# A change to a kernel

A Trainium2 kernel in raw Bass. Each change is traced through the code before it is run; then its result is given, and at the end why.

## The inputs

From the reference program:

~~~python
D_MODEL = 1024
BATCH = 1
SEQ = 1024
DEPTH = 2
SSM_WIDTH = D_MODEL // 2
SSM_GROUP = 16
SSM_GROUPS = SSM_WIDTH // SSM_GROUP
SSM_STATE = 64
DT_MIN = 1e-3
DT_MAX = 1e-1
N_HEADS = 8
QK_NOPE = 64
QK_ROPE = 32
QK_DIM = QK_NOPE + QK_ROPE
V_DIM = 64
Q_LORA = 256
KV_LORA = 128
ROPE_BASE = 10000.0
Q_BLOCK = 128
D_FF = -(-8 * D_MODEL // (3 * 256)) * 256
N_MOD = 6
EPS = 1e-6
IN_SIZES = (SSM_WIDTH, Q_LORA, KV_LORA, QK_ROPE, D_MODEL, D_MODEL)
IN_COLS = SSM_WIDTH + Q_LORA + KV_LORA + QK_ROPE + 2 * D_MODEL
kernel_name = "hybrid_s5_mla_adaln_trunk"
~~~

The reference program's inputs, by name, type and shape:

~~~text
x: float32 [1, 1024, 1024]
c: float32 [1, 1024]
positions: int32 [1, 1024]
w_ada: float32 [2, 1024, 6144]
b_ada: float32 [2, 6144]
norm1_g: float32 [2, 1024]
w_in: float32 [2, 1024, 2976]
ssm_a_re: float32 [2, 32, 64]
ssm_a_im: float32 [2, 32, 64]
ssm_log_dt: float32 [2, 32]
ssm_b_re: float32 [2, 32, 64, 16]
ssm_b_im: float32 [2, 32, 64, 16]
ssm_c_re: float32 [2, 32, 16, 64]
ssm_c_im: float32 [2, 32, 16, 64]
ssm_d: float32 [2, 512]
w_glu: float32 [2, 512, 512]
b_glu: float32 [2, 512]
w_a_out: float32 [2, 512, 1024]
q_norm_g: float32 [2, 256]
w_uq: float32 [2, 256, 768]
kv_norm_g: float32 [2, 128]
w_uk: float32 [2, 128, 512]
w_uv: float32 [2, 128, 512]
w_b_out: float32 [2, 512, 1024]
w_out: float32 [2, 1024, 1024]
norm2_g: float32 [2, 1024]
w_gate: float32 [2, 1024, 2816]
w_up: float32 [2, 1024, 2816]
w_down: float32 [2, 2816, 1024]
final_g: float32 [1024]
~~~

## The kernel

This version passes the check below. Parts that the changes do not touch are left out, as marked.

~~~python
from contextlib import ExitStack
import math
import numpy as np
import concourse.bass as bass
from concourse import mybir
from concourse.alu_op_type import AluOpType as ALU
ACT = mybir.ActivationFunctionType
F32 = mybir.dt.float32
F32R = mybir.dt.float32r
BF16 = mybir.dt.bfloat16
I32 = mybir.dt.int32
P = 128
# ... lines 13 to 21 left out
SSM_GROUP, SSM_STATE = 16, 64
# ... lines 23 to 27 left out
    def __init__(self, sem, per_layer, before=0):
        self.sem, self.per_layer, self.before = sem, per_layer, before
# ... lines 30 to 48 left out
def column_rows(c, b_ada, norm1_g, norm2_g, b_glu, q_norm_g, kv_norm_g, final_g):
    rows = np.zeros((P, b_ada.shape[0], ROWS), np.float32)
    for first, v in ((ROW_B_ADA, b_ada), (ROW_N1, norm1_g), (ROW_N2, norm2_g), (ROW_BGLU, b_glu), (ROW_QN, q_norm_g),
                     (ROW_KVN, kv_norm_g), (ROW_C, c), (ROW_FG, final_g[None])):
        n = v.shape[1] // P
        rows[:, :, first:first + n] = v.reshape(v.shape[0], n, P).transpose(2, 0, 1)
    return rows
# ... lines 56 to 67 left out
def trunk(nc, x, c, positions, pos_q, row_consts, state_space, rope_const, w_ada, w_in, w_glu, w_a_out, w_uq, w_uk, w_uv,
# ... lines 69 to 72 left out
    TT = SEQ // P
    HALF = SEQ // 2
    SSM = w_glu.shape[1]
    G, N_STATE, M = SSM // SSM_GROUP, SSM_STATE, SSM_GROUP
# ... lines 77 to 80 left out
    PAIRS = HEADS // 2
    FT = w_gate.shape[2] // P
    SPLIT = (0, SSM, SSM + Q_LORA, SSM + Q_LORA + KV_LORA, SSM + Q_LORA + KV_LORA + QK_ROPE)
    assert (D, SEQ, SSM, G, N_STATE, M, Q_LORA, KV_LORA, HEADS) == (1024, 1024, 512, 32, 64, 16, 256, 128, 8)
    assert CH * M == P and FT % 2 == 0
# ... lines 86 to 90 left out
    Y_ORDER = (0, 2, 1, 3)
# ... lines 92 to 112 left out
    u_dram = nc.dram_tensor("u_scratch", (G, M, CH, NC), F32, kind="Internal").ap()
    y_dram = nc.dram_tensor("y_scratch", (G, M, CH, NC), F32, kind="Internal").ap()
# ... lines 115 to 119 left out
    with ctx:
# ... lines 121 to 155 left out
        s5p = sb("s5p", [P, 4 * G * M + 4 * G])
        b_st, b_sw, c_st, c_sw = (s5p[:, n * G * M:(n + 1) * G * M].rearrange("p (g m) -> p g m", m=M) for n in range(4))
        a_t = s5p[:, 4 * G * M:4 * G * M + 2 * G].rearrange("p (i g) -> p i g", i=2)
        d_t, ldt = (s5p[:, 4 * G * M + n * G:4 * G * M + (n + 1) * G] for n in (2, 3))
# ... lines 160 to 208 left out
        o_un = sb("o_un", [P, SEQ])
# ... lines 210 to 217 left out
        c_n = sb("c_n", [P, G, M])
# ... lines 219 to 224 left out
        toe = sb("toe", [P, 2, CH, M, 4])
# ... lines 226 to 231 left out
        toe_col = sb("toe_col", [P, M, 4])
        assert where[0] <= zero + 148 * K
        where[0] = tables_at
        m_1 = sb("m_1", [P, 2, 4, CH, M])
        be = sb("be", [P, 2, 4, CH, M])
        m_tmp = sb("m_tmp", [P, 2, 4, CH, M])
# ... lines 238 to 240 left out
        d_col = sb("d_col", [P, G, M])
        toe_g = sb("toe_g", [P, 4, CH, M])
        assert where[0] <= tables_at + 24 * K
        place(8)
        yt = sb("yt", [P, 4, SEQ])
        y_lo_a = sb("y_lo_a", [P, 2, SEQ], F32R)
        place(32)
        y_hi = sb("y_hi", [P, 4, SEQ], F32R)
        glu_s = sb("glu_s", [P, 2, SEQ])
        place(140)
        y_lo_b = sb("y_lo_b", [P, 2, SEQ], F32R)
# ... lines 252 to 316 left out
        ps = ctx.enter_context(nc.psum_tensor("ps", [P, 8, 512], F32))
# ... lines 318 to 320 left out
        def count(name, per_layer, before=0, credit=0):
            counter = Count(ctx.enter_context(nc.semaphore(name)), per_layer, before + credit)
            if credit:
                credits.append((counter, credit))
            return counter
# ... lines 326 to 338 left out
        rows_loaded = [count(f"rows{n}_loaded", 0) for n in range(4)]
# ... lines 340 to 397 left out
        pt_hi_done = count("pt_hi_done", 32 * PAIRS)
        pt_ready = [count("pt0_ready", 16 * PAIRS, credit=1),
                    count("pt1_ready", 16 * PAIRS, credit=1)]
        pv_mm = count("pv_mm", 8 * PAIRS, credit=1)
        o_part = count("o_part", 4 * PAIRS)
        o_sum = count("o_sum", 4 * PAIRS)
        o_norm = count("o_norm", 2 * PAIRS)
        o_hi_done = count("o_hi_done", 2 * PAIRS)
        o_ready = count("o_ready", 2 * PAIRS)
        s5_loaded = count("s5_loaded", 16)
        s5_pe = count("s5_pe", 8, -1, credit=2)
        s5_dve = count("s5_dve", S5_DVE_STEPS)
        s5_act = count("s5_act", 3)
        mat_step = count("mat_step", 6 * 8, credit=1)
        ut_loaded = [count("ut0_loaded", 64 * 4), count("ut1_loaded", 64 * 4)]
        s5_tr = count("s5_tr", 8)
        s5_tr_ev = count("s5_tr_ev", 8)
        toe_col_mm = count("toe_col_mm", 8)
        toe_col_done = count("toe_col_done", 8)
        toe_loaded = count("toe_loaded", 16 * CH * 8)
        toe_ready = count("toe_ready", 8)
        v_mm = count("v_mm", 8)
# ... lines 420 to 426 stand in the diff
        yg_hi_done = count("yg_hi_done", 4)
        yg_ready = count("yg_ready", 4)
        gl_loaded = count("gl_loaded", 32 * KT)
        mg_free = count("mg_free", KT, credit=2)
        mg_step = count("mg_step", 2 * KT)
        mg_hi_done = count("mg_hi_done", KT)
        mg_ready = count("mg_ready", KT)
        x_back = [count("x_back_first", 16), count("x_back_rest", 16)]
        wo_ev = count("wo_ev", KT + 2, credit=2)
        blocks_loaded = [count(f"block{s}_loaded", 16 * LAST) if s not in (0, 6) else
                         count(f"block{s}_loaded", 16 * FT) for s in (0, 1, 2, 3, 6, 7)]
        blocks_loaded[4:4] = (None, None)
        block_sum = count("block_sum", 4 * (LAST - 1))
        block_hi = count("block_hi", 9 * LAST - 1)
        block_lo = count("block_lo", 9 * LAST - 1)
        slot_used = [count("slot0_used", 2 * LAST + 1), count("slot1_used", 2 * LAST),
                     count("slot2_used", 3 * LAST + 1), count("slot3_used", 2 * (LAST - 1), credit=1)]
        tail_used = count("tail_used", 2)
        e1_sum = count("e1_sum", 4)
        e_sum = count("e_sum", 12)
        e_hi = count("e_hi", 16)
        e1_ready = count("e1_ready", 4)
# ... lines 449 to 459 left out
        def wait(eng, counter, l, n):
            if counter.at(l, n) > 0:
                eng.wait_ge(counter.sem, counter.at(l, n))
        def apart(eng):
            eng.sem_inc(waited.sem, 1)
# ... lines 465 to 516 left out
        def block_lo_part(pool, l, f, name, i=0):
            s, r = block_slot(f, name), RAW_SLOT[name]
            pool.wait_ge(block_hi.sem, block_hi.at(l, block_number(f, name) + 1) + 18 * i)
            pool.tensor_tensor(block_view(wlo, s), blocks[:, r, :], block_view(whi, s).bitcast(F32), ALU.subtract)\
# ... lines 521 to 526 left out
        def tail_lo_part(pool, l, name):
# ... lines 528 to 530 left out
            pool.tensor_tensor(e3_hi[:, j, :], blocks[:, r, :], e1_hi[:, j, :].bitcast(F32), ALU.subtract)\
# ... lines 532 to 544 left out
        def split_lo(pool, l, n, q=0, pieces=PLAIN):
            s = n % 2
            pool.wait_ge(w_hi_done.sem, w_hi_done.at(l, n + 1) + 2 * q)
            for dst, src in pieces:
                last = pool.tensor_tensor(dst(wlo[:, s, :]), src(raw[:, s, :]), dst(whi[:, s, :].bitcast(F32)),
                                          ALU.subtract)
# ... lines 551 to 561 left out
            for o, (_, x_l) in zip(outs, xs):
                pe.matmul(o, w_h, x_l, start=False, stop=False)
            return [pe.matmul(o, w_l, x_h, start=False, stop=last) for o, (x_h, _) in zip(outs, xs)]
        def halves(hi, lo, k):
            return [(hi[:, k, t * HALF:(t + 1) * HALF], lo[:, k, t * HALF:(t + 1) * HALF]) for t in range(2)]
        S5_LAG = (6,) * DEPTH
        S5_ORDER = (4, 5, 0, 1, 2, 3, 6, 7)
        def first_group(b):
            return 4 * S5_ORDER[b]
        STEPS = 2 * TT * PAIRS
        U_ORDER = ((2, 0), (2, 1), (0, 0), (0, 1), (1, 0), (1, 1), (3, 0), (3, 1))
        U_BANK = ((2, 3), (4, 5), (0, 1), (7, 6))
        U_TILES = (1, 3, 2, 0)
        U_FIRST = 4
        H_ORDER = [(0, k) for k in range(5)] + [(1, k) for k in range(5)] + [(t, k) for k in range(5, KT) for t in range(2)]
        def rb_bank(l, o):
            return (5, 4 if l == DEPTH else 5, 4, 5)[o]
        def t_tile(o, k):
            if o == 2:
                return t_low[:, k, :] if k < 4 else t_up[:, k - 4, :]
            if o == 3:
                return t_late[:, (k + 4) % 8, :]
# ... lines 584 to 590 stand in the diff
            if step < 0 or step >= STEPS:
                return None
            if g < 6:
                if i == 0:
                    return (None, (VS, 0, 1), (KO, 0, 0), (KO, 0, 1), None, None)[g]
                return ((QO, i, 0), (QO, i, 1), (VS, i, 0), (VS, i, 1), None, None)[g]
            if 9 <= g <= 13 and i + 1 < PAIRS:
                return ((QE, i + 1, 0), (QE, i + 1, 1), (KE, i + 1, 0), None, (KE, i + 1, 1))[g - 9]
            return None
        def pair_sides(i):
            return 8 * i + (2 if i else 0)
        def odd_keys(i, part):
            if i % 2:
                return (kb_hi, kb_lo)[part][:, :]
            return (k_hi, k_lo)[part][:, 1, :]
        def head_keys(i, head, part):
            return odd_keys(i, part) if head else (k_hi, k_lo)[part][:, 0, :]
        def side_number(kind, i, t):
            return pair_sides(i) + {QE: 0, KE: 2, QO: 4, VS: 6, KO: 8}[kind] + t
        def query_number(kind, i, t):
            return 4 * i + (2 if kind == QO else 0) + t
        def key_number(kind, i, t):
# ... lines 613 to 615 left out
        def half_cols(t):
            return slice(t * HALF, (t + 1) * HALF)
        def tile_products(pe, s, bank, hi, lo, kts, n_cols=P, col=0, first=True, last=True):
            kts = list(kts)
            view_h = whi[:, s, :].rearrange("p (k n) -> p k n", n=n_cols)
            view_l = wlo[:, s, :].rearrange("p (k n) -> p k n", n=n_cols)
            for wk, xk in kts:
                end = products(pe, [ps[:, bank, :], ps[:, bank + 1, :]], view_h[:, wk, col:col + P],
                               view_l[:, wk, col:col + P], halves(hi, lo, xk),
                               first and wk == kts[0][0], last and wk == kts[-1][0])
# ... lines 626 to 631 left out
        def _(sp):
# ... lines 633 to 648 left out
            for l in range(DEPTH):
# ... lines 650 to 653 left out
                def tile_unit(n, w, col, kts=KT):
                    src = w[:, col].rearrange("(k p) n -> p k n", p=P)
                    dst = raw[:, n % 2, 0:kts * P].rearrange("p (k n) -> p k n", k=kts)
                    h = kts // 2
                    return [(dst[:, 0:h, :], src[:, 0:h, :]), (dst[:, h:kts, :], src[:, h:kts, :])]
# ... lines 659 to 752 left out
                def scales_back(i, head):
# ... lines 754 to 756 left out
                    if i:
                        wait(sp, o_norm, l, n - 1)
# ... lines 759 to 767 left out
                for i in range(PAIRS):
# ... lines 769 to 774 left out
                    else:
# ... lines 776 to 782 left out
                        for j in range(CH):
                            sp.dma_start(yt[:, :, j * NC:(j + 1) * NC],
# ... lines 785 to 800 left out
                def down_unit(n, rows, d):
                    src = w_down[l][rows, d * 4 * P:(d + 1) * 4 * P].rearrange("(k p) n -> k p n", p=P)
# ... lines 803 to 821 left out
                def load_block(name, f, i=0):
                    tile = f + 2 * i
                    r = RAW_SLOT[name]
                    if name[:2] == "DN":
                        rows = bass.ds((tile - 1 + name.endswith("END")) * P, P)
                        src = w_down[l][rows, HALF * int(name[2]):HALF * (int(name[2]) + 1)]
# ... lines 828 to 893 left out
            for t in range(2):
                for k in range(KT):
                    sp.wait_ge(fin_t.sem, KT * t + k + 1)
                    sp.dma_start(out[k * P:(k + 1) * P, half_cols(t)], fin[:, k, half_cols(t)]).then_inc(out_done.sem, 16)
            sp.wait_ge(out_done.sem, 32 * KT)
        @block.gpsimd
        def _(pool):
# ... lines 901 to 904 left out
            def add_squares(l, occ, t, k):
# ... lines 906 to 910 left out
                total = sq_sum[:, half_cols(t)]
                pool.tensor_tensor(total, sq_ring[:, 2 * t, :] if k == 1 else total, sq_ring[:, 2 * t + k % 2, :],
                                   ALU.add).then_inc(sq_added[t].sem, 1)
            for l in range(DEPTH):
                def matrices(b):
# ... lines 916 to 918 left out
                    def by_powers(v, powers):
                        return v[:, grp, powers].unsqueeze(3).broadcast_to([P, 4, CH, M])
                    def by_channels(v):
                        return v[:, grp, :].unsqueeze(2).broadcast_to([P, 4, CH, M])
# ... lines 923 to 934 left out
                    def outputs():
                        wait(pool, s5_pe, l, b)
                        combine(m_1[:, j], nre, c_st, im, c_sw, slice(0, CH), ALU.subtract)
# ... lines 938 to 952 left out
                for n in range(ahead + 16, U_KR + 1):
                    column_lo(n)
                split_lo(pool, l, U_HEAD, 0, HEAD)
                split_lo(pool, l, U_HEAD + 1, 0, HEAD)
                wait(pool, w_lo_done, l, U_HEAD + 2)
                def rotary_lo(head):
                    wait(pool, kr_hi_done, l, head + 1)
                    low, high = (head_keys(head - 1, 1, part)[64:P, :] for part in (1, 0))
                    pool.tensor_tensor(low, kr_t[64:P, 0, :], high.bitcast(F32), ALU.subtract).then_inc(kr_ready[1].sem, 1)
                def query_lo(kind, i, t):
                    n = query_number(kind, i, t)
                    head = 1 if kind == QO else 0
                    wait(pool, q_hi_done, l, n + 1)
                    pool.tensor_tensor(q_lo[:, head, half_cols(t)], q_f[:, half_cols(t)],
                                       q_hi[:, head, half_cols(t)].bitcast(F32), ALU.subtract).then_inc(q_ready.sem, 1)
                def head_norm(i, head):
                    rows, n = slice(64 * head, 64 * head + 64), 2 * i + head
                    wait(pool, inv_loaded, l, 16 * (n + 1))
                    wait(pool, o_sum, l, 4 * i + 2 * head + 2)
                    pool.tensor_tensor(o_un[rows, :], o_un[rows, :], inv_bc[rows, :], ALU.mult).then_inc(o_norm.sem, 1)
                def head_lo(i, head):
                    rows, n = slice(64 * head, 64 * head + 64), 2 * i + head
# ... lines 975 to 980 stand in the diff
                    for t in range(2):
                        query_lo(QO, i, t)
                    if i == 0:
                        wait(pool, q_ready, l, 4)
                        for n in (1, 2):
                            rotary_lo(n)
                        wait(pool, kr_ready[1], l, 2)
                    if i:
                        head_lo(i - 1, 0)
                    for u in range(2):
                        if i + 1 < PAIRS:
                            split_lo(pool, l, U_HEAD + 2 * (i + 1) + u, 0, HEAD)
                        else:
                            split_lo(pool, l, U_GLU + u)
                    if i:
                        unit_ready(pool, l, U_HEAD + 2 * i + 3)
                        apart(pool)
                        head_norm(i - 1, 1)
                        wait(pool, o_norm, l, 2 * i)
                        apart(pool)
                    if i + 1 < PAIRS:
                        for t in range(2):
# ... lines 1003 to 1014 stand in the diff
                split_lo(pool, l, U_MERGE)
                wait(pool, w_lo_done, l, U_MERGE + 1)
                apart(pool)
                head_norm(PAIRS - 1, 1)
                head_lo(PAIRS - 1, 1)
                wait(pool, o_ready, l, 2 * PAIRS)
                apart(pool)
                for n in range(1, KT):
                    split_lo(pool, l, U_MERGE + n)
                split_lo(pool, l, U_OUT)
                split_lo(pool, l, U_OUT + 1)
                for n in range(KT - 2):
                    split_lo(pool, l, U_OUT + n + 2)
                    if n:
                        for t in range(2):
                            add_squares(l, 1, t, n)
                add_squares(l, 1, 0, KT - 2)
                add_squares(l, 1, 0, KT - 1)
                split_lo(pool, l, U_FFN)
                add_squares(l, 1, 1, KT - 2)
                add_squares(l, 1, 1, KT - 1)
                def e_lo_part(m, j):
                    wait(pool, e_hi, l, 3 * j + m + 3)
                    value, hi, lo = ((t_late[:, j, :], e2_hi[:, j, :], e2_lo[:, j, :]),
                                     (t_late[:, 4 + j, :], e3_hi[:, j, :], e3_lo[:, j, :]),
                                     (t_low[:, j, :], h_hi[:, j, half_cols(1)], h_lo[:, j, half_cols(1)]))[m - 2]
                    pool.tensor_tensor(lo, value, hi.bitcast(F32), ALU.subtract).then_inc(e_ready.sem, 1)
# ... lines 1042 to 1071 left out
        def _(pe):
# ... lines 1073 to 1105 left out
            for l in range(DEPTH):
# ... lines 1107 to 1145 left out
                def batch_states(b):
# ... lines 1147 to 1155 left out
                    for g in range(4):
                        last = pe.matmul(ps[:, 6, g * M:(g + 1) * M], be[:, j, g, :, :].rearrange("p j m -> p (j m)"),
# ... lines 1158 to 1246 left out
                def scores(step):
# ... lines 1248 to 1260 left out
                    for t in range(2):
                        kk = half_cols(t)
                        first = pe.matmul(ps[:, b + t, :], q_hi[:, head, q], head_keys(i, head, 0)[:, kk], start=True, stop=False)
                        if g == 6:
                            first.then_inc(unit_used.sem, 1)
                        pe.matmul(ps[:, b + t, :], q_hi[:, head, q], head_keys(i, head, 1)[:, kk], start=False, stop=False)
                        last = pe.matmul(ps[:, b + t, :], q_lo[:, head, q], head_keys(i, head, 0)[:, kk], start=False, stop=True)
                    last.then_inc(s_mm.sem, 1)
                def transposes(T):
                    wait(pe, p_exp, l, T + 1)
                    if T == 0:
                        wait(pe, side_out, l, 7)
                    for t in range(2):
                        if T:
                            wait(pe, pt_ready[t], l, T)
                        for k in range(4):
                            kt = 4 * t + k
                            last = pe.transpose(ps[:, 4 + t, k * P:(k + 1) * P], probs[:, T % 2, kt * P:(kt + 1) * P],
                                                ident[:, 0:P])
                        last.then_inc(pt_mm.sem, 1)
                def outputs(n, part):
                    i, m = divmod(n // 2, 4)
                    head = m // 2
# ... lines 1284 to 1294 stand in the diff
                        last = pe.matmul(out_, v_both, pt_lo[:, n % 2, k, :], start=False, stop=(k == TT - 1))
                    if part:
                        last.then_inc(pv_mm.sem, 1)
                wait(pe, lat_rb_ready, l, 2)
                wait(pe, lat_ready, l, 3)
                for t in range(2):
                    queries(QE, 0, t, t)
                for t in range(2):
                    keys(0, t, 2 + t)
                queries(QO, 0, 0, 4)
                queries(QO, 0, 1, 5)
                wait(pe, kr_done, l, 2)
                values(0, 0, 6)
                for step in range(STEPS + 4):
                    if 2 <= step < STEPS + 2:
                        transposes(step - 2)
                    if step < STEPS:
                        scores(step)
                    if step >= 4:
                        outputs((step - 4) // 2, step % 2)
                    side = side_of(step)
                    if side:
                        kind, i, t = side
                        wait(pe, side_out, l, side_number(*side))
                        if kind in (QE, QO):
                            queries(kind, i, t, 7)
                        elif kind == VS:
                            values(i, t, 7)
                        else:
                            keys(i, t, 7)
                def glu_products(a, nn, k):
                    return tile_products(pe, a, 4 * a + 2 * nn, y_hi[:, k - k % 2:k - k % 2 + 2, :], (y_lo_a, y_lo_b)[k // 2],
                                         [(k, k % 2)], first=(k == 0), last=(k == Y_ORDER[-1]), n_cols=2 * P, col=nn * P)
                for a in range(2):
# ... lines 1329 to 1335 stand in the diff
                            for k in kts:
                                end = glu_products(a, nn, k)
                            if kts[-1] == Y_ORDER[-1]:
                                end[1].then_inc((glu_mm, unit_used)[nn].sem, 1)
                for t in range(KT):
                    j = t % 2
                    unit_ready(pe, l, U_MERGE + t)
                    wait(pe, mg_free, l, t - 1)
                    if t == 0:
                        wait(pe, glu_sig, l, 2)
                    for k in range(PAIRS):
                        if t == 0:
                            wait(pe, o_ready, l, 2 * (k + 1))
                        tile_products(pe, j, 4 * j + 2, o_hi, o_lo, [(4 + k, k)], first=(k == 0), last=(k == PAIRS - 1))
                    for k in range(4):
                        if t == 0:
                            wait(pe, yg_ready, l, k + 1)
                        end = tile_products(pe, j, 4 * j, yg_hi, yg_lo, [(k, k)], first=(k == 0), last=(k == 3))
                    end[1].then_inc(unit_used.sem, 1)
                for n in range(KT - 2):
                    unit_ready(pe, l, U_OUT + n)
                    wait(pe, wo_ev, l, n - 1)
# ... lines 1358 to 1377 left out
                first_half, second_half = half_cols(0), half_cols(1)
# ... lines 1379 to 1398 left out
                def down_tiles(f, i, banks, tiles):
                    side = (f - 1) % 2
                    for d in tiles:
# ... lines 1402 to 1409 left out
                        end = products(pe, [ps[:, b, :], ps[:, b + 1, :]], block_view(whi, s, d % 4),
                                       block_view(wlo, s, d % 4),
                                       [(hid_hi[side][:, half_cols(t)], hid_lo[side][:, half_cols(t)]) for t in range(2)],
# ... lines 1413 to 1440 left out
                def plain_part(name, t):
# ... lines 1442 to 1445 left out
                    for j in range(4):
                        w_h, w_l, cols_ = block_view(whi, s, j), block_view(wlo, s, j), half_cols(t)
                        pe.matmul(bank, w_h, h_hi[:, k + j, cols_], start=k + j == 0, stop=False)
                        pe.matmul(bank, w_h, h_lo[:, k + j, cols_], start=False, stop=False)
                        end = pe.matmul(bank, w_l, h_hi[:, k + j, cols_], start=False, stop=k + j == KT - 1)
# ... lines 1451 to 1466 left out
                def tail_products(half, d, part):
                    j, hid = TAIL_PLACE[f"DN{d // 4}" + ("", "_END")[part]], 1 - LAST % 2 if part == 0 else LAST % 2
                    cols_ = slice((d % 4) * P, (d % 4 + 1) * P)
                    end = products(pe, [ps[:, TAIL_BANK[half][d], :]], e1_hi[:, j, cols_], e3_hi[:, j, cols_],
                                   [(hid_hi[hid][:, half_cols(half)], hid_lo[hid][:, half_cols(half)])],
# ... lines 1472 to 1580 left out
        def _(act):
            def copy(dst, src):
                return act.activation(dst, src, ACT.Copy)
# ... lines 1584 to 1588 left out
            def square(l, occ, t, k, tile=None):
                wait(act, sq_added[t], l, (KT - 1) * occ + (max(k - 2, 1) if k >= 2 else 0))
                act.activation(sq_ring[:, 2 * t + k % 2, :], x_sb[:, k if tile is None else tile, half_cols(t)], ACT.Square)\
# ... lines 1592 to 1597 left out
            def norm_rows(l, o):
                wait(act, rb_mm, l, o + 1)
                copy(rb[:, half_cols(o)], ps[:, rb_bank(l, o), :]).then_inc(rb_ready.sem, 1)
            def hidden_hi(l, o, k):
                n = h_number(o, k)
                wait(act, t_ready, l, n + 1)
                act.activation(h_hi[:, k, half_cols(o % 2)], t_tile(o, k), ACT.Identity,
# ... lines 1605 to 1632 left out
            for l in range(DEPTH):
# ... lines 1634 to 1652 left out
                for n, (ct, side) in enumerate(U_ORDER):
# ... lines 1654 to 1660 left out
                    copy(u_t[:, ct, half_cols(side)], ps[:, U_BANK[ct][side], :]).then_inc(z_act.sem, 1)
# ... lines 1662 to 1666 left out
                def batch_transposed(b):
                    wait(act, s5_tr, l, b + 1)
                    copy(mt[:, b % 2, :, :], ps[:, 4, :].rearrange("p (g n) -> p g n", g=4)).then_inc(s5_tr_ev.sem, 1)
                def batch_toeplitz(b):
                    wait(act, toe_col_done, l, b + 1)
                    for r in range(CH):
                        act.dma_start(toe[0:P - r * M, b % 2, r, :, :], toe_col[r * M:P, :, :]).then_inc(toe_loaded.sem, 16)
                def batch_by_group(b):
                    wait(act, toe_loaded, l, 16 * CH * (b + 1))
                    copy(toe_g[:, :, :, :], toe[:, b % 2, :, :, :].rearrange("p r m g -> p g r m")).then_inc(toe_ready.sem, 1)
# ... lines 1677 to 1710 left out
                def latent(n):
                    a = LATENT_ORDER[n]
                    wait(act, unit_used, l, U_CKV + n + 1)
                    copy(lat[a][:, :], pair(LATENT_BANK[n]))
# ... lines 1715 to 1720 left out
                def latent_scale(side):
                    wait(act, lat_rb_mm, l, side + 1)
                    copy(lat_rb[side][:, :], pair(2 * side)).then_inc(lat_rb_ready.sem, 1)
                def latent_hi(n):
                    wait(act, lat_t, l, n + 1)
                    copy(latn_hi[:, LATENT_ORDER[n], :], lat[LATENT_ORDER[n]][:, :]).then_inc(lat_hi_done.sem, 1)
# ... lines 1727 to 1747 left out
                split_hi(act, l, U_HEAD + 1, 0, HEAD)
                def rotary_key(head):
                    wait(act, kr_done, l, 3)
                    high = head_keys(head - 1, 1, 0) if head else k_hi[:, 0, :]
                    copy(high[64:P, :], kr_t[64:P, 0, :]).then_inc(kr_hi_done.sem, 1)
                def query_hi(kind, i, t):
                    head = 1 if kind == QO else 0
                    wait(act, side_out, l, side_number(kind, i, t) + 1)
                    copy(q_hi[:, head, half_cols(t)], q_f[:, half_cols(t)]).then_inc(q_hi_done.sem, 1)
                def key_hi(kind, i, t, bank):
                    head = 1 if kind == KO else 0
                    wait(act, side_mm, l, side_number(KE if i else kind, i, t) + 1)
                    copy(head_keys(i, head, 0)[0:64, half_cols(t)], ps[64 * head:64 * head + 64, bank, :])\
                        .then_inc(k_hi_done.sem, 1)
                def value_hi(i, t, bank):
                    wait(act, side_mm, l, side_number(VS, i, t) + 1)
                    copy(v_st[:, 4 * t:4 * t + 4, 0::3, :], ps[:, bank, :].rearrange("p (k a n) -> p k a n", k=4, a=2))\
                        .then_inc(v_hi_done.sem, 1)
                def head_part(M):
                    i, m = divmod(M, 4)
                    head = m // 2
                    rows, rest = (slice(64 * h, 64 * h + 64) for h in (head, 1 - head))
# ... lines 1770 to 1776 stand in the diff
                    copy(o_hi[rows, i, :], o_un[rows, :]).then_inc(o_hi_done.sem, 1)
                for t in range(2):
                    query_hi(QE, 0, t)
                for t in range(2):
                    key_hi(KE, 0, t, 2 + t)
                rotary_key(0)
                table(ACT.Exp)
                for t in range(2):
                    query_hi(QO, 0, t)
                value_hi(0, 0, 6)
                for side in y_stored:
                    wait(act, side, l, 64 * 4)
                for step in range(STEPS + 5):
                    i, g = divmod(step, 2 * TT)
                    if step >= 8 and step % 4 == 0:
                        head_part((step - 8) // 4)
                    side = side_of(step - 1)
                    if side:
                        if side[0] == VS:
                            value_hi(*side[1:], 7)
                        elif side[0] in (KE, KO):
                            key_hi(*side, 7)
                    if 2 <= step < STEPS + 2:
# ... lines 1800 to 1802 left out
                        for t in range(2):
                            wait(act, pt_mm, l, 2 * T + t + 1)
                            copy(pt_hi[:, T // 2 % 2, 4 * t:4 * t + 4, (T % 2) * P:(T % 2 + 1) * P],
                                 ps[:, 4 + t, :].rearrange("p (k n) -> p k n", k=4)).then_inc(pt_hi_done.sem, 1)
                    if 1 <= step <= STEPS:
# ... lines 1808 to 1828 left out
                    if step in Y_STEPS:
                        n = Y_STEPS.index(step)
                        wait(act, s_mm, l, STEPS - TT if n < 2 else STEPS)
                        wait(act, yt_loaded, l, 16 * CH)
                        copy(y_hi[:, Y_ORDER[n], :], yt[:, Y_ORDER[n], :]).then_inc(y_hi_done.sem, 1)
                def glu_hi(n):
                    wait(act, glu_mul, l, n + 1)
                    copy(yg_hi[:, n, :], glu_s[:, n % 2, :]).then_inc(yg_hi_done.sem, 1)
# ... lines 1837 to 1854 left out
                with act.Fori(0, 4) as i:
                    for j in range(2):
                        split_hi(act, l, U_MERGE + j + 2, i)
                        act.wait_ge(mg_step.sem, mg_step.at(l, 2 * j + 2) + 4 * i)
                        copy(mg_hi[:, bass.ds(2 * i + j, 1), :].rearrange("p o n -> p (o n)"), m_sum[:, :])\
# ... lines 1860 to 1891 left out
                def e_hi_part(m, j):
# ... lines 1893 to 1900 left out
                    value, hi = ((t_low[:, j, :], e1_hi[:, j, :]), (t_late[:, j, :], e2_hi[:, j, :]),
                                 (t_late[:, 4 + j, :], e3_hi[:, j, :]), (t_low[:, j, :], h_hi[:, j, half_cols(1)]))[m - 1]
                    copy(hi, value).then_inc(e_hi.sem, 1)
# ... lines 1904 to 1913 left out
                def hid_hi_part(f, t, i=0):
# ... lines 1915 to 1919 left out
                    copy(hid_hi[f % 2][:, half_cols(t)], s_half[:, t, :]).then_inc(hid_hi_done.sem, 1)
# ... lines 1921 to 1927 left out
                def p1_copy(f, i, up_banks):
                    act.wait_ge(slot_used[0].sem, slot_used[0].at(l, 2 * f) + 4 * i)
                    act.wait_ge(c_sum.sem, c_sum.at(l, 5 * (f - 2)) + 10 * i)
                    copy(c_part[:, 0, :], ps[:, up_banks, :]).then_inc(p1_copied.sem, 1)
# ... lines 1932 to 2017 left out
        def _(dve):
            def lo_of(out, value, hi):
                return dve.tensor_tensor(out, value, hi.bitcast(F32), ALU.subtract)
            dve.memset(mean_col[:, :], 1.0 / D).then_inc(dve_const.sem, 1)
            dve.memset(eps_col[:, :], EPS).then_inc(dve_const.sem, 1)
            for rows, v in ((slice(0, 64), -1.0), (slice(64, P), 1.0)):
                dve.memset(sgn[rows, :], v).then_inc(dve_const.sem, 1)
                dve.memset(nsgn[rows, :], -v).then_inc(dve_const.sem, 1)
            for counter, n in credits:
                dve.sem_inc(counter.sem, n)
            def row_products(dst, rows, factors):
                return dve.tensor_tensor_reduce(out=rows, in0=rows, in1=factors, scale=1.0, scalar=0.0,
                                                op0=ALU.mult, op1=ALU.add, accum_out=dst)
            def ada_product(l, n, m, rows=ada_raw, factors=c_bc):
# ... lines 2032 to 2034 left out
                row_products(mod[:, m, k:k + 1], rows[:, k % 2, :], factors[:, :]).then_inc(ada_used.sem, 1)
# ... lines 2036 to 2047 left out
            def reduce_angle(counted, src, tmp, dst):
                counted(dve.tensor_scalar(tmp, src, 1.0 / (2 * math.pi), ROUND, ALU.mult, ALU.add))
                counted(dve.tensor_scalar(tmp, tmp, ROUND, None, ALU.subtract))
# ... lines 2051 to 2068 left out
            def mask_rows(k):
                if k >= 2:
                    dve.wait_ge(mask_step.sem, k - 1)
                dve.scalar_tensor_tensor(mask_t[:, k % 2, :], pos_f[:, :], hi_bias[:, k:k + 1], pos_lo[:, :],
                                         ALU.subtract, ALU.add).then_inc(mask_sum.sem, 1)
# ... lines 2074 to 2114 left out
            def hidden_scaled(l, o, k):
                cols_, n = half_cols(o % 2), h_number(o, k)
                row = ps[:, rb_bank(l, o), :] if o >= 2 else rb[:, cols_]
# ... lines 2118 to 2123 left out
                dve.scalar_tensor_tensor(t_tile(o, k), x_sb[:, k, cols_], (a1, a2)[o // 2][:, k:k + 1], row,
                                         ALU.mult, ALU.mult).then_inc(t_ready.sem, 1)
            def hidden_lo(l, o, k):
                cols_, n = half_cols(o % 2), h_number(o, k)
# ... lines 2128 to 2132 left out
                dve.scalar_tensor_tensor(h_lo[:, k, cols_], t_tile(o, k), mod[:, 3 * (o // 2), k:k + 1],
                                         h_hi[:, k, cols_].bitcast(F32), ALU.add, ALU.subtract).then_inc(h_ready.sem, 1)
# ... lines 2135 to 2139 left out
            for l in range(DEPTH):
# ... lines 2141 to 2188 left out
                while m < 16:
# ... lines 2190 to 2194 left out
                    for part, (x_a, x_b), op in ((0, (0, 1), ALU.subtract), (1, (1, 0), ALU.add)):
# ... lines 2196 to 2207 left out
                s5(dve.tensor_scalar(v[S_NR], pw_re[:, :, 1], 1.0, None, ALU.subtract), False)
# ... lines 2209 to 2214 left out
                for dst, x_a, x_b, op in ((v[S_CR], v[S_NR], pw_im[:, :, 1], ALU.add),
                                          (v[S_CI], pw_im[:, :, 1], v[S_NR], ALU.subtract)):
# ... lines 2217 to 2221 left out
                cr, sci = (v[t].unsqueeze(2).broadcast_to([P, G, M]) for t in (S_CR, S_SCI))
# ... lines 2223 to 2225 left out
                s5(dve.tensor_tensor(bb_sw[:, :, :], tmp[2], b_st[:, :, :], ALU.subtract))
# ... lines 2227 to 2230 left out
                s5(dve.tensor_tensor(d_col[:, :, :], ident[:, P - M:P].unsqueeze(1).broadcast_to([P, G, M]),
                                     d_t[:, :].unsqueeze(2).broadcast_to([P, G, M]), ALU.mult))
                assert n_s5[0] == S5_DVE_STEPS, n_s5[0]
                def rotations(b):
# ... lines 2235 to 2241 left out
                    for side, (x_a, x_b), op in ((0, (0, 1), ALU.subtract), (1, (1, 0), ALU.add)):
# ... lines 2243 to 2245 left out
                def states(b):
# ... lines 2247 to 2254 left out
                    dve.tensor_tensor(toe_col[:, :, :].rearrange("p m g -> p g m"), d_col[:, first_group(b):first_group(b) + 4, :],
                                      ps[:, 6, 0:4 * M].rearrange("p (g m) -> p g m", g=4), ALU.add)\
# ... lines 2257 to 2320 left out
                def key_rotated():
                    wait(dve, kr_done, l, 2)
                    dve.tensor_tensor(kr_t[64:P, 0, :], kr_t[64:P, 0, :], kr_t[64:P, 1, :], ALU.add).then_inc(kr_done.sem, 1)
                def query_rotated(kind, i, t, bank):
                    n = query_number(kind, i, t)
                    wait(dve, side_mm, l, side_number(kind, i, t) + 1)
                    if n >= 2:
                        wait(dve, q_ready, l, n - 1)
                    dve.tensor_tensor(q_f[:, half_cols(t)], ps[:, bank, :], tq[:, half_cols(t)], ALU.mult)\
                        .then_inc(side_out.sem, 1)
                def key_lo(kind, i, t, bank):
                    head = 1 if kind == KO else 0
                    wait(dve, k_hi_done, l, key_number(kind, i, t) + 1)
                    high, low = (head_keys(i, head, part)[0:64, half_cols(t)] for part in range(2))
                    end = lo_of(low, ps[64 * head:64 * head + 64, bank, :], high)
                    if kind == KO or not i:
                        end.then_inc(side_out.sem, 1)
                def value_lo(i, t, bank):
                    wait(dve, v_hi_done, l, 2 * i + t + 1)
                    lo_of(v_st[:, 4 * t:4 * t + 4, 1:3, :], ps[:, bank, :].rearrange("p (k a n) -> p k a n", k=4, a=2),
                          v_st[:, 4 * t:4 * t + 4, 0::3, :]).then_inc(side_out.sem, 1)
                def head_sum(M):
# ... lines 2343 to 2349 stand in the diff
                    if i:
                        wait(dve, inv_stored, l, 16 * (2 * (i - 1) + head + 1))
                    dve.reciprocal(row_inv[:, head, :], row_sum[:, head, :]).then_inc(p_inv.sem, 1)
                for t in range(2):
                    query_rotated(QE, 0, t, t)
                key_rotated()
                for t in range(2):
                    key_lo(KE, 0, t, 2 + t)
                wait(dve, kr_hi_done, l, 1)
                lo_of(k_lo[64:P, 0, :], kr_t[64:P, 0, :], k_hi[64:P, 0, :]).then_inc(kr_ready[0].sem, 1)
                for t in range(2):
                    query_rotated(QO, 0, t, 4 + t)
                wait(dve, mask_loaded, l, 16)
                for step in range(STEPS + 5):
                    i, g = divmod(step, 2 * TT)
                    if step >= 8 and step % 4 == 0:
                        head_sum((step - 8) // 4)
                    side = side_of(step - 1)
                    if side:
                        if side[0] == VS:
                            value_lo(*side[1:], 7)
                        elif side[0] in (KE, KO):
                            key_lo(*side, 7)
                        else:
                            query_rotated(*side, 7)
                    if 2 <= step < STEPS + 2:
                        T = step - 2
                        for t in range(2):
                            wait(dve, pt_hi_done, l, 2 * T + t + 1)
                            at = (slice(None), T // 2 % 2, slice(4 * t, 4 * t + 4), slice((T % 2) * P, (T % 2 + 1) * P))
                            lo_of(pt_lo[at], ps[:, 4 + t, :].rearrange("p (k n) -> p k n", k=4), pt_hi[at])\
                                .then_inc(pt_ready[t].sem, 1)
                    if step < STEPS:
                        wait(dve, s_mm, l, step + 1)
                        apart(dve)
                        s = pair(2 * (step % 2))
                        dve.tensor_tensor_reduce(out=s, in0=s, in1=mask[:, step % TT, :], scale=1.0, scalar=3e38,
                                                 op0=ALU.add, op1=ALU.min, accum_out=neg_max[:, step % 2:step % 2 + 1])\
                            .then_inc(s_max.sem, 1)
                    if side and side[0] == KE:
                        key_lo(KO, *side[1:], 7)
                    if step == 0:
                        value_lo(0, 0, 6)
                    if g == 9:
# ... lines 2394 to 2400 stand in the diff
                        lo_of((y_lo_a, y_lo_b)[q // 2][:, q % 2, :], yt[:, q, :], y_hi[:, q, :]).then_inc(y_ready.sem, 1)
                for n in range(4):
                    wait(dve, glu_sig, l, n + 1)
                    dve.tensor_tensor(glu_s[:, n % 2, :], yt[:, n, :], glu_s[:, n % 2, :], ALU.mult).then_inc(glu_mul.sem, 1)
                    wait(dve, yg_hi_done, l, n + 1)
                    lo_of(yg_lo[:, n, :], glu_s[:, n % 2, :], yg_hi[:, n, :]).then_inc(yg_ready.sem, 1)
                apart(dve)
                with dve.Fori(0, 4) as i:
                    for j in range(2):
                        dve.wait_ge(unit_used.sem, unit_used.at(l, U_MERGE + j + 1) + 2 * i)
                        dve.wait_ge(gl_loaded.sem, gl_loaded.at(l, 32 * (j + 1)) + 64 * i)
                        dve.tensor_tensor(m_ab[:, 0, :], pair(4 * j), gl[:, 0, :], ALU.mult).then_inc(mg_step.sem, 1)
                        dve.tensor_tensor(m_ab[:, 1, :], pair(4 * j + 2), gl[:, 1, :], ALU.mult).then_inc(mg_free.sem, 1)
                        dve.wait_ge(mg_step.sem, mg_step.at(l, 2 * j + 1) + 4 * i)
                        dve.wait_ge(mg_free.sem, mg_free.at(l, j + 1) + 2 * i)
                        dve.tensor_tensor(m_sum[:, :], m_ab[:, 0, :], m_ab[:, 1, :], ALU.add).then_inc(mg_step.sem, 1)
                        dve.wait_ge(mg_hi_done.sem, mg_hi_done.at(l, j + 1) + 2 * i)
                        tile = bass.ds(2 * i + j, 1)
                        lo_of(mg_lo[:, tile, :].rearrange("p o n -> p (o n)"), m_sum[:, :],
                              mg_hi[:, tile, :].rearrange("p o n -> p (o n)")).then_inc(mg_ready.sem, 1)
                for n in range(KT - 2):
                    if n in (0, 2):
# ... lines 2423 to 2439 left out
                def block_sums(f, names, i=0):
                    for name in names:
# ... lines 2442 to 2449 left out
                        elif name == "S2":
# ... lines 2451 to 2454 left out
                            sum_ = dve.tensor_tensor(s2, s1, a11, ALU.subtract)
                        elif name == "S3":
                            for r in (0, 2):
                                dve.wait_ge(blocks_loaded[r].sem, blocks_loaded[r].at(l, 16 * f) + 32 * i)
                            sum_ = dve.tensor_tensor(a21, a11, a21, ALU.subtract)
                        else:
                            dve.wait_ge(blocks_loaded[1].sem, blocks_loaded[1].at(l, 16 * f) + 32 * i)
                            dve.wait_ge(block_lo.sem, block_lo.at(l, block_number(f, "S2") + 1) + 18 * i)
                            sum_ = dve.tensor_tensor(s2, a12, s2, ALU.subtract)
                        sum_.then_inc(block_sum.sem, 1)
                def last_out(n, t):
                    x_tile = x_sb[:, n, half_cols(t)]
# ... lines 2467 to 2475 left out
                dve.tensor_tensor(sh_step[:, :], mod[:, 3, 4:KT], mod[:, 3, 0:4], ALU.subtract).then_inc(sh_ready.sem, 1)
# ... lines 2477 to 2490 left out
                def low_sum(j):
                    dve.tensor_tensor(t_low[:, j, :], t_late[:, 4 + j, :], t_low[:, j, :], ALU.subtract)\
                        .then_inc(e1_sum.sem, 1)
                def upper_sums(j):
                    t12, t22, shift = t_late[:, 4 + j, :], t_late[:, j, :], mod[:, 3, 4 + j:5 + j]
                    dve.scalar_tensor_tensor(t12, t22, sh_step[:, j:j + 1], t12, ALU.add, ALU.subtract)\
                        .then_inc(e_sum.sem, 1)
                    dve.scalar_tensor_tensor(t22, t22, shift, t_low[:, j, :], ALU.add, ALU.subtract).then_inc(e_sum.sem, 1)
                    wait(dve, e_sum, l, 3 * j + 2)
                    dve.scalar_tensor_tensor(t_low[:, j, :], t_up[:, j, :], shift, t22, ALU.add, ALU.subtract)\
# ... lines 2501 to 2504 left out
                def hid_lo_part(f, t, i=0):
                    dve.wait_ge(hid_hi_done.sem, hid_hi_done.at(l, 2 * f + t + 1) + 4 * i)
                    lo_of(hid_lo[f % 2][:, half_cols(t)], s_half[:, t, :], hid_hi[f % 2][:, half_cols(t)])\
# ... lines 2508 to 2590 left out
                def last_down(t, k):
# ... lines 2592 to 2598 left out
                    x_tile = x_sb[:, d, half_cols(t)]
# ... lines 2600 to 2632 left out
            def result(t, k):
                cols_ = half_cols(t)
                dve.scalar_tensor_tensor(fin[:, k, cols_], x_sb[:, k, cols_], cols[:, 0, ROW_FG + k:ROW_FG + k + 1],
# ... lines 2636 to 2675 left out
~~~

## The check

Each version is built for the chip and then run in the instruction-level simulator with its race detector on. The run must end, and the outputs must be finite and agree with the reference within bounds. A version can fail by a data race, a semaphore race, a deadlock, NaN or inf, wrong values, a read of memory that it has not written, or a refusal by the build. The simulator fills memory that was never written with NaN and refuses most reads of bytes that still belong to an earlier tile.

## Change 1, to the kernel above

~~~diff
--- before.py
+++ after.py
@@ -420,7 +420,8 @@
         rot_step = count("rot_step", 18 * 8, credit=1)
         y_gelu = count("y_gelu", 8, credit=1)
         y_hi_done = count("y_hi_done", 4)
-        y_ready = count("y_ready", 4)
+        y_first = count("y_first", 2)
+        y_ready = count("y_ready", 2)
         glu_mm = count("glu_mm", 2)
         glu_sig = count("glu_sig", 4)
         glu_mul = count("glu_mul", 4, credit=1)
@@ -584,7 +585,10 @@
             return t_ring[:, h_number(o, k) % 4, :]
         def h_number(o, k):
             return H_ORDER.index((o, k)) if o < 2 else KT * o + k
-        Y_STEPS = (STEPS - 4, STEPS - 2, STEPS + 2, STEPS + 3)
+        Y_STEPS = (STEPS - 6, STEPS - 2, STEPS + 2, STEPS + 3)
+        LAST_TILES = 4 * PAIRS - 1
+        def output_bank(M):
+            return 7 if M == LAST_TILES else 6
         QE, KE, QO, VS, KO = range(5)
         def side_of(step):
             i, g = divmod(step, 2 * TT)
@@ -975,6 +979,11 @@
                     wait(pool, o_hi_done, l, n + 1)
                     pool.tensor_tensor(o_lo[rows, i, :], o_un[rows, :], o_hi[rows, i, :].bitcast(F32), ALU.subtract)\
                         .then_inc(o_ready.sem, 1)
+                def y_low(n):
+                    q = Y_ORDER[n]
+                    wait(pool, y_hi_done, l, n + 1)
+                    pool.tensor_tensor((y_lo_a, y_lo_b)[q // 2][:, q % 2, :], yt[:, q, :], y_hi[:, q, :].bitcast(F32),
+                                       ALU.subtract).then_inc(y_first.sem, 1)
                 for t in range(2):
                     query_lo(QE, 0, t)
                 for i in range(PAIRS):
@@ -1003,12 +1012,15 @@
                             query_lo(QE, i + 1, t)
                         wait(pool, q_ready, l, 4 * i + 6)
                         apart(pool)
+                    if i == PAIRS - 1:
+                        y_low(0)
                     if i:
                         head_lo(i - 1, 1)
                     head_norm(i, 0)
                     if i:
                         wait(pool, o_ready, l, 2 * i)
                         apart(pool)
+                y_low(1)
                 head_lo(PAIRS - 1, 0)
                 wait(pool, o_ready, l, 2 * PAIRS - 1)
                 apart(pool)
@@ -1284,11 +1296,11 @@
                     if n % TT == 0:
                         wait(pe, side_out, l, pair_sides(i) + 7 + part)
                     if part == 0:
-                        if n % 2 == 0 and n:
+                        if n % 2 == 0 and n and n // 2 != LAST_TILES:
                             wait(pe, o_sum, l, n // 2)
                         for ready in pt_ready:
                             wait(pe, ready, l, 2 * (n + 1))
-                    out_ = ps[:, 6, (n % 2) * 2 * P:(n % 2 + 1) * 2 * P]
+                    out_ = ps[:, output_bank(n // 2), (n % 2) * 2 * P:(n % 2 + 1) * 2 * P]
                     for k in range(4 * part, 4 * part + 4):
                         v_both = v_st[:, k, 2 * head:2 * head + 2, :].rearrange("p a n -> p (a n)")
                         pe.matmul(out_, v_both, pt_hi[:, n % 2, k, :], start=(k == 0), stop=False)
@@ -1329,7 +1341,10 @@
                     unit_ready(pe, l, U_GLU + a)
                     for kts in (Y_ORDER[:2], Y_ORDER[2:]) if a == 0 else (Y_ORDER,):
                         if a == 0:
-                            wait(pe, y_ready, l, 2 if kts[0] == 0 else 4)
+                            if kts[0] == 0:
+                                wait(pe, y_first, l, 2)
+                            else:
+                                wait(pe, y_ready, l, 2)
                         for nn in range(2):
                             if 2 * a + nn == 3:
                                 wait(pe, o_sum, l, 4 * PAIRS)
@@ -1770,7 +1785,7 @@
                     if i and m % 2 == 0:
                         wait(act, o_ready, l, 2 * (i - 1) + head + 1)
                     wait(act, pv_mm, l, 2 * (M + 1))
-                    copy(o_un[rows, half_cols(m % 2)], ps[rest, 6, :]).then_inc(o_part.sem, 1)
+                    copy(o_un[rows, half_cols(m % 2)], ps[rest, output_bank(M), :]).then_inc(o_part.sem, 1)
                 def head_hi(i, head):
                     rows = slice(64 * head, 64 * head + 64)
                     wait(act, o_norm, l, 2 * i + head + 1)
@@ -2343,7 +2358,7 @@
                     i, m = divmod(M, 4)
                     rows, cols_ = slice(64 * (m // 2), 64 * (m // 2) + 64), half_cols(m % 2)
                     wait(dve, o_part, l, M + 1)
-                    dve.tensor_tensor(o_un[rows, cols_], ps[rows, 6, :], o_un[rows, cols_], ALU.add)\
+                    dve.tensor_tensor(o_un[rows, cols_], ps[rows, output_bank(M), :], o_un[rows, cols_], ALU.add)\
                         .then_inc(o_sum.sem, 1)
                 def head_scale(i, head):
                     wait(dve, p_exp, l, 2 * TT * i + TT * (head + 1))
@@ -2394,7 +2409,7 @@
                         head_scale(i, 0)
                     if i and g == 1:
                         head_scale(i - 1, 1)
-                    if step - 1 in Y_STEPS:
+                    if step - 1 in Y_STEPS[2:]:
                         n = Y_STEPS.index(step - 1)
                         q = Y_ORDER[n]
                         wait(dve, y_hi_done, l, n + 1)
~~~

### Trace

**Step 1. Hunks.**
- H1: `y_ready` (4 per layer) splits into `y_first` (2) and `y_ready` (2); one more semaphore.
- H2: `Y_STEPS[0]` goes from STEPS-4 to STEPS-6; `LAST_TILES` = 15; `output_bank(M)` gives 7 for M=15, else 6.
- H3: new Pool `y_low(n)`: waits `y_hi_done`, reads `yt`, `y_hi`, writes `y_lo_a/b`, increments `y_first`.
- H4: `y_low(0)` in trip i=3; `y_low(1)` after the loop.
- H5: PE `outputs` skips the `o_sum` wait for n//2=15 and writes `output_bank(n // 2)`.
- H6: PE GLU waits `y_first` 2, then `y_ready` 2.
- H7, H8: ACT `head_part` and DVE `head_sum` read `output_bank(M)`.
- H9: DVE low parts only for `Y_STEPS[2:]`.

**Step 2. Numbers.** HEADS=8 gives PAIRS=4; TT=8; STEPS=64; Y_STEPS=(58, 62, 66, 67). `Y_ORDER` = (0, 2, 1, 3).

**Step 3. Counts.** `y_first`: `y_low(0)` and `y_low(1)`, 2 per layer. `y_ready`: DVE runs steps 0..68; `step - 1` in (66, 67) means steps 67 and 68, n=2,3, so 2 per layer. `Y_STEPS.index` is still taken on the full tuple, so q=1,3. PE's first group (0, 2) needs q=0,2, exactly those of Pool; the second needs q=1,3. Each semaphore has one incrementing engine and is waited only at the full count.

**Step 4. Legality of `y_low`.** All operands are SBUF. Pool writing an F32R tile by subtraction is legal for the builder in the form of `query_lo`, and the operands span partitions 0..127 alike. n=0 writes `y_lo_a[:, 0, :]`, n=1 writes `y_lo_b[:, 0, :]`. `y_hi` is written by ACT before `y_hi_done` n+1, and ACT waited `yt_loaded` first, so `yt` is landed too.

**Step 5. Does the earlier `y_hi` write hit live bytes?** At step 58 ACT waits `s_mm` STEPS-TT = 56, the same bound as at step 60 before. Scores 0..55 are complete: the whole even head of pair 3. `y_hi` sits at `place(32)`, `y_lo_a` at place 8 plus 16 KiB, `y_lo_b` at `place(140)`. The attention tiles that share these bytes are left out. The bound 56 indicates that tiles q=0,2 lie over data last read by scores up to 55. Among what else ACT passed between steps 58 and 60: `head_part(13)` at 60 (`pv_mm` 28) and `pt_mm` waits. `head_part(12)` at step 56 already waited `pv_mm` 26. If the shared bytes were needed by later PE work, the printed wait does not show it.

**Step 6. Pool writes of `y_lo` against earlier Pool and DVE work.** Before, DVE wrote `y_lo_a[:, 0]` at step 61, in DVE order after its own accesses. Now Pool writes it after `y_hi_done` 1. That chain covers `s_mm` 56, which follows PE waits on `side_out` and `q_ready` of pair 3. Pool's nearest preceding lines in trip 3 are `head_norm(2, 1)`, `wait(pool, o_norm, l, 6)`, `apart`, and the two `split_lo` calls with `unit_ready(..., U_HEAD + 9)`. The Trainium skill, GPSIMD Engine Reference, states that consecutive Pool instructions are no barrier between cores, so only those waits count; they cover `o_un` and the split units. `y_low` touches neither `o_un` nor `o_lo`, so its neighbours `head_lo` and `head_norm` share no printed operand. `y_low(1)` waits `y_hi_done` 2, which follows ACT step 62. The aliasing of `y_lo_b` is in left-out lines.

**Step 7. Deadlock through `y_low(0)`?** Pool stalls until ACT step 58. What ACT needs up to then from Pool: `head_part(12)` at step 56 has i=3, m=0, head 0 and waits `o_ready` 5, given by `head_lo(2, 0)`, earlier in trip 3. `head_part(14)` at step 64 waits `o_ready` 6 from `head_lo(2, 1)`, after `y_low(0)`, but ACT reaches it after step 58. `head_hi(2, 1)` needs `o_norm` 6, given before `y_low(0)`. SP `scales_back` waits `o_norm` n-1 for `inv_loaded`; n=6 needs 5, already given. `yt_loaded` is issued by SP inside its pair loop under left-out waits. DVE `head_scale(3, 0)` at step 57 waits `inv_stored` 80, from pair 2. No printed cycle.

**Step 8. Deadlock through `y_low(1)`?** It waits on ACT step 62, after `wait(pool, o_ready, l, 6)` and `head_norm(3, 0)`. That norm needs `o_sum` 14: `head_sum(13)` at DVE step 60, following ACT `head_part(13)` at step 60. ACT's `head_hi(3, 0)` needs only `o_norm` 7, given before `y_low(1)`. `o_ready` 7 comes after and is waited by PE's merge at k=3. ACT steps 60 to 62 need nothing Pool gives later.

**Step 9. Bank 7 for n=30, 31 (PE steps 64 to 67): is it free?** Side products use bank 7. For i=3, `side_of` gives g=0..3: QO, QO, VS, VS at steps 48..51; g 9..13 gives none, since i+1 = PAIRS. The last is VS t=1, number 26+6+1 = 33, whose `value_lo` raises `side_out` to 34. `outputs(24, 1)` waits `pair_sides(3) + 7 + 1` = 34. `value_lo` waited `v_hi_done`, so the ACT read is covered. The `key_lo(KO, 3, 1, 7)` read at DVE step 46 carries an increment that lies below 34. Bank 7 is free long before step 64.

**Step 10. The dropped `o_sum` wait.** It guarded bank 6 against M=14's readers; M=15 now goes elsewhere. `start=(k == 0)` opens each group; the Trainium skill, PSUM — Partial Sum Buffer, states that it clears bits over the bank, not data, so n=30's finished columns 0..255 survive n=31's start. `head_part(15)` waits `pv_mm` 32, `head_sum(15)` waits `o_part` 16: the accesses to bank 7 are serial. Readers of bank 6 for M=14 (ACT and DVE step 64) now overlap, of the writes of PE `outputs`, those to bank 7 only. `pt_hi`/`pt_lo` stay under the `pt_ready` waits, which remain.

**Step 11. Later users of banks 6 and 7.** `glu_products` uses banks 4a+2nn and +1: (a=1, nn=1) writes 6 and 7 under `wait(pe, o_sum, l, 4 * PAIRS)` = 16, which covers M=14 and M=15 readers. Banks 0,1,2,3 for a=0: before, `y_ready` 2 came from DVE step 63, which did not cover ACT's reads of scores 62/63 either; those are covered by `transposes(63)` waiting `p_exp` 64. Banks 4,5 for (a=1, nn=0): `outputs(31, 0)` waited `pt_ready` 64. The swap to `y_first` loses no cover for these banks.

**Step 12. DVE reads of `yt` later.** `glu_mul` reads `yt[:, n]` after `glu_sig`, downstream of PE and `yt_loaded`. Next-layer overwrites of `yt` follow `y_first` through PE.

**Step 13. Weighing.** Counts match, bank 7 is closed by `side_out` 34 and `o_sum` 16, and no cycle appears. The riskiest new access is Pool's write of `y_lo_a[:, 0]` after `y_hi_done` 1, over bytes whose earlier owners are left out; it is closed by ACT's `wait(act, s_mm, l, STEPS - TT ...)` behind `wait(pool, y_hi_done, l, n + 1)`. A race there is possible but not shown by the printed lines. The version is expected to pass.

Verdict before the run: it passes the check (chance of passing: 73 in 100).

### Result

The version failed with a data race.

~~~text
RaceCondition: Serialization hazard (Pool instruction with Q7 core 4 reading SBUF partitions 64-79 then Pool instruction with Q7 core 0 reading SBUF partitions 64-79): the earlier instruction is Pool instruction #146 and engine Pool is only synchronized with Pool instructions through #145 when the current instruction issues; two Q7 cores both reading, or both writing, the same 16 SBUF partitions at the same time can corrupt data and hang the Pool engine (seen on trn2 hardware). Make the Pool engine wait for the earlier instruction's completion before it issues the current one.
Earlier instruction:
I-1795 :  PL TensorTensor wait:S[y_hi_done]>=1 out=[dt.float32r@y_lo_a_125_set:[[2048, 128], [1, 1024]]] in=[dt.float32@yt_124_set:[[4096, 128], [1, 1024]], dt.float32@y_hi_126_set:[[4096, 128], [1, 1024]]] op=AluOpType.subtract  update:S[y_first]++1
Current instruction:
I-1797 :  PL TensorTensor wait:S[o_hi_done]>=6 out=[dt.float32r@o_lo_104_set+264192:[[4096, 64], [1, 1024]]] in=[dt.float32@o_un_101_set+65536:[[1024, 64], [1, 1024]], dt.float32@o_hi_103_set+264192:[[4096, 64], [1, 1024]]] op=AluOpType.subtract  update:S[o_ready]++1
~~~

## Trying a fix

The message names two Pool reads of partitions 64-79. The earlier one is `y_low(0)`: it waits for `y_hi_done` 1, spans 128 partitions from 0, and its core 4 serves 64-79. The current one waits for `o_hi_done` 6 = 2 * 2 + 1 + 1, so it is `head_lo(2, 1)` in trip i = 3. Its operands start at partition 64, so its core 0 serves the same 64-79. The change put `y_low(0)` directly before it, behind the `o_norm` 6 wait and `apart`, which cover only earlier Pool work; the wait for `o_hi_done` counts ACT's work. The repair must wait for `y_first` 1 between the two, with `apart`, as the neighbouring lines do. This keeps the early place of `y_low(0)`. `y_low(1)` needs nothing: `o_ready` 6 precedes it, `head_lo(3, 0)` starts at partition 0, and `o_ready` 7 is waited for before `head_norm(3, 1)`.

~~~diff
--- before.py
+++ after.py
@@ -1015,4 +1015,6 @@
                     if i == PAIRS - 1:
                         y_low(0)
+                        wait(pool, y_first, l, 1)
+                        apart(pool)
                     if i:
                         head_lo(i - 1, 1)
~~~

The wait for `y_first` 1 is met by `y_low(0)` itself, which needs nothing from later Pool lines, so it adds no cycle. `y_low(1)` increments `y_first` only after that wait in Pool order, so the count is exact and the totals stay 2 per layer. The remaining risk is a hidden race of the earlier `y_hi` or `y_lo` writes over bytes whose owners stand in left-out lines; it is judged the smaller chance. Chance of passing: 80 in 100.

The patched version passed the check.

The run confirms that a wait for `y_first` 1 and `apart(pool)` before `head_lo(2, 1)` close the hazard; `y_low(1)` passed with no wait for `y_first` after it. The patch cures the fault, though the patched version was not run on a chip. It gives up any overlap of `y_low(0)` with the Pool lines that follow. Moving `y_low(0)` beside `y_low(1)`, behind the existing `o_ready` 6 wait, is another place (not run).

## Why change 1 failed

The deciding rule comes from the message: two Q7 cores must not both read, or both write, the same 16 partitions at once, whatever the tensors. Before the change, `wait(pool, o_norm, l, 2 * i)` and `apart(pool)` stood directly before this `head_lo` in trip 3. On trn2, such a meeting has been seen to corrupt data and hang the engine; whether it happens depends on timing, and this version was not run on a chip.

The trace in hindsight. Step 6 went wrong: "`y_low` touches neither `o_un` nor `o_lo`, so its neighbours `head_lo` and `head_norm` share no printed operand." It assumed that Pool neighbours conflict only through shared bytes, and it never compared partition ranges and their start partitions, although step 4 had noted 0..127.

The printed Pool code shows the pattern. Where an instruction on all 128 partitions is followed by work on rows 64:128, a wait on one of Pool's own semaphores stands in between, even with disjoint tensors (the one before `head_norm(i - 1, 1)` likely goes through `unit_ready`, whose body is left out):
- `wait(pool, q_ready, l, 4)` before `rotary_lo`
- `wait(pool, q_ready, l, 4 * i + 6)` before `head_lo(i - 1, 1)`
- `wait(pool, w_lo_done, l, U_MERGE + 1)` before `head_norm(PAIRS - 1, 1)`

`y_low(0)` made a new switch of this kind in trip 3, with no wait after it.

Step 13 named the wrong riskiest access. The patched version keeps that `y_lo_a` write under the same `y_hi_done` wait, and the check raised nothing there. Step 8 has a slip: PE's merge at k=3 waits for `o_ready` 8, from `head_lo(3, 1)`, not 7; this does not change its conclusion. The deciding counts in steps 3, 9 and 10 hold.

To carry over. When a Pool instruction is inserted, compare the partitions of its operands, not only its tensors, with those of the Pool instructions before and after it that no wait keeps apart from it. The Q7 cores are counted from the start partition of an operand. Where two reads, or two writes, overlap in partitions but start at different ones, so that different cores serve the same 16 partitions, the later instruction needs a wait or an explicit drain that covers the earlier one's completion. An instruction on 0..127 next to one on rows 64:128 is such a case; next to one on rows 0:64 it is not. A wait that stands in front of the insert does not cover the insert.
